# Split first w_in block load into column halves; interleave the low-part computation with the first modulation

A Trainium2 kernel in raw Bass, reviewed for correctness before it was run.

## The reference

~~~python
import jax, jax.numpy as jnp
from jax import lax
import numpy as np
D_MODEL = 1024
BATCH = 1
SEQ = 256
DEPTH = 1
DEC_BATCH = 8
DEC_SEQ = 4
PAST_LEN = 2048
PAGE_SIZE = 128
POOL_WINDOWS = (2, 4, 8, 16)
POOL_GROUPS = 4
POOL_GROUP_DIM = D_MODEL // 8
D_POOL = POOL_GROUPS * POOL_GROUP_DIM
POOL_BUF = 16 - 1
RET_HEADS = 4
RET_DK = D_MODEL // 8
RET_DV = D_MODEL // 4
D_RET_K = RET_HEADS * RET_DK
D_RET_V = RET_HEADS * RET_DV
RET_CHUNK = 128
ROPE_BASE = 10000.0
IN_WIDTHS = (D_POOL, D_RET_K, D_RET_K, D_RET_V, D_RET_V, D_MODEL, D_MODEL)
D_IN = D_POOL + 2 * D_RET_K + 2 * D_RET_V + 2 * D_MODEL
N_EXPERTS = 64
TOP_K = 8
N_GROUPS = 8
TOPK_GROUPS = 4
D_EXPERT = D_MODEL // 4
ROUTED_SCALE = 2.5
N_MOD = 6
EPS = 1e-6
kernel_name = "hybrid_pool_retention_moe_decode_step"
def rmsnorm(x, g):
    xf = x.astype(jnp.float32)
    y = xf * lax.rsqrt(jnp.mean(xf * xf, axis=-1, keepdims=True) + EPS)
    return (y * g.astype(jnp.float32)).astype(x.dtype)
def modulate(h, shift, scale):
    return h * (1 + scale[:, None, :]) + shift[:, None, :]
def split_columns(z):
    outs, off = [], 0
    for w in IN_WIDTHS:
        outs.append(z[..., off:off + w])
        off += w
    return outs
def rotary(x, pos):
    half = x.shape[-1] // 2
    inv = jnp.power(ROPE_BASE, -jnp.arange(half, dtype=jnp.float32) / half)
    ang = pos.astype(jnp.float32)[:, None] * inv[None, :]
    cos = jnp.cos(ang)[None, :, None, :]
    sin = jnp.sin(ang)[None, :, None, :]
    xf = x.astype(jnp.float32)
    x1, x2 = xf[..., :half], xf[..., half:]
    return jnp.concatenate([x1 * cos - x2 * sin, x1 * sin + x2 * cos], axis=-1).astype(x.dtype)
def pool_mix(u_ext, start_pos, L):
    B = u_ext.shape[0]
    uf = u_ext.astype(jnp.float32)
    cs = jnp.concatenate([jnp.zeros((B, 1, D_POOL), jnp.float32), jnp.cumsum(uf, axis=1)], axis=1)
    pos = start_pos + jnp.arange(L, dtype=jnp.int32)
    outs = []
    for gi, w in enumerate(POOL_WINDOWS):
        lo, hi = gi * POOL_GROUP_DIM, (gi + 1) * POOL_GROUP_DIM
        win = cs[:, POOL_BUF + 1:POOL_BUF + 1 + L, lo:hi] - cs[:, POOL_BUF + 1 - w:POOL_BUF + 1 - w + L, lo:hi]
        cnt = jnp.minimum(w, pos + 1).astype(jnp.float32)
        outs.append(win / cnt[None, :, None])
    mean = jnp.concatenate(outs, axis=-1)
    return (mean - uf[:, POOL_BUF:]).astype(u_ext.dtype)
def retention_scan(S0, q, k, v, log_g, chunk):
    B, L, H, _ = q.shape
    nc = L // chunk
    idx = jnp.arange(chunk, dtype=jnp.float32)
    diff = idx[:, None] - idx[None, :]
    causal = diff >= 0
    intra = jnp.where(causal[None], jnp.exp(log_g[:, None, None] * jnp.maximum(diff, 0.0)[None]), 0.0)
    q_dec = jnp.exp(log_g[None, :] * (idx[:, None] + 1.0))
    k_dec = jnp.exp(log_g[None, :] * (chunk - 1.0 - idx[:, None]))
    s_dec = jnp.exp(log_g * chunk)
    def to_chunks(t):
        return t.reshape(B, nc, chunk, *t.shape[2:]).swapaxes(0, 1)
    def step(S, qkv):
        qc, kc, vc = qkv
        qf, kf, vf = qc.astype(jnp.float32), kc.astype(jnp.float32), vc.astype(jnp.float32)
        scores = jnp.einsum('bchd,bmhd->bhcm', qf, kf) * intra[None]
        inner = jnp.einsum('bhcm,bmhe->bche', scores, vf)
        cross = jnp.einsum('bchd,bhde->bche', qf * q_dec[None, :, :, None], S)
        S_new = s_dec[None, :, None, None] * S + jnp.einsum('bchd,bche->bhde', kf * k_dec[None, :, :, None], vf)
        return S_new, inner + cross
    S_fin, o = lax.scan(step, S0, (to_chunks(q), to_chunks(k), to_chunks(v)))
    o = o.swapaxes(0, 1).reshape(B, L, H, -1)
    return o, S_fin
def token_mixer(h, pool_prefix, S0, start_pos, chunk, log_g,
                w_in, w_pool_group, pool_scale, w_branch_pool, w_branch_ret, w_out):
    B, L, _ = h.shape
    u, q, k, v, g, gate_a, gate_b = split_columns(h @ w_in)
    u_ext = jnp.concatenate([pool_prefix.astype(u.dtype), u], axis=1)
    pm = pool_mix(u_ext, start_pos, L)
    pm = jnp.einsum('blgc,gcd->blgd', pm.reshape(B, L, POOL_GROUPS, POOL_GROUP_DIM), w_pool_group)
    pm = pm.reshape(B, L, D_POOL) * pool_scale
    a = pm @ w_branch_pool
    pos = start_pos + jnp.arange(L, dtype=jnp.int32)
    qh = rotary(q.reshape(B, L, RET_HEADS, RET_DK), pos)
    kh = rotary(k.reshape(B, L, RET_HEADS, RET_DK), pos) * (RET_DK ** -0.5)
    vh = v.reshape(B, L, RET_HEADS, RET_DV)
    o, S_new = retention_scan(S0, qh, kh, vh, log_g, chunk)
    o = o * lax.rsqrt(jnp.mean(o * o, axis=-1, keepdims=True) + EPS)
    o = o.reshape(B, L, D_RET_V).astype(h.dtype)
    r = (jax.nn.silu(g) * o) @ w_branch_ret
    merged = jax.nn.sigmoid(gate_a) * a + jax.nn.sigmoid(gate_b) * r
    return merged @ w_out, u_ext[:, -POOL_BUF:], S_new
def moe(h, w_router, b_router, w_exp_gate, w_exp_up, w_exp_down, w_sh_gate, w_sh_up, w_sh_down):
    T = h.shape[0]
    s = jax.nn.sigmoid(h.astype(jnp.float32) @ w_router.astype(jnp.float32))
    sb = s + b_router.astype(jnp.float32)
    grp_score = lax.top_k(sb.reshape(T, N_GROUPS, N_EXPERTS // N_GROUPS), 2)[0].sum(-1)
    _, gidx = lax.top_k(grp_score, TOPK_GROUPS)
    gmask = jax.nn.one_hot(gidx, N_GROUPS, dtype=jnp.float32).sum(1) > 0
    emask = jnp.repeat(gmask, N_EXPERTS // N_GROUPS, axis=1)
    _, eidx = lax.top_k(jnp.where(emask, sb, -jnp.inf), TOP_K)
    sel = jnp.take_along_axis(s, eidx, axis=1)
    wts = sel / jnp.sum(sel, axis=-1, keepdims=True) * ROUTED_SCALE
    gates = jnp.einsum('tke,tk->te', jax.nn.one_hot(eidx, N_EXPERTS, dtype=jnp.float32), wts)
    def expert_step(acc, ew):
        g_e, wg, wu, wd = ew
        hid = jax.nn.silu(h @ wg) * (h @ wu)
        return acc + g_e[:, None] * (hid @ wd).astype(jnp.float32), None
    acc, _ = lax.scan(expert_step, jnp.zeros((T, D_MODEL), jnp.float32),
                      (gates.T, w_exp_gate, w_exp_up, w_exp_down))
    shared = (jax.nn.silu(h @ w_sh_gate) * (h @ w_sh_up)) @ w_sh_down
    return (acc + shared.astype(jnp.float32)).astype(h.dtype)
def setup_inputs(seed: int = 0) -> dict:
    key = jax.random.key(seed)
    ks = jax.random.split(key, 32)
    nrm = jax.random.normal
    f32 = jnp.float32
    inp = {
        "x_prompt": nrm(ks[0], (BATCH, SEQ, D_MODEL), f32),
        "x_sample": nrm(ks[1], (DEC_BATCH, DEC_SEQ, D_MODEL), f32),
        "c_prompt": nrm(ks[2], (BATCH, D_MODEL), f32),
        "c_sample": nrm(ks[3], (DEC_BATCH, D_MODEL), f32),
        "state_pool": nrm(ks[4], (DEPTH, DEC_BATCH, POOL_BUF, D_POOL), f32),
        "state_ret": 0.5 * nrm(ks[5], (DEPTH, DEC_BATCH, RET_HEADS, RET_DK, RET_DV), f32),
        "w_ada": 0.5 * D_MODEL ** -0.5 * nrm(ks[6], (DEPTH, D_MODEL, N_MOD * D_MODEL), f32),
        "b_ada": 0.01 * nrm(ks[7], (DEPTH, N_MOD * D_MODEL), f32),
        "g_norm1": 1.0 + 0.01 * nrm(ks[8], (DEPTH, D_MODEL), f32),
        "w_in": D_MODEL ** -0.5 * nrm(ks[9], (DEPTH, D_MODEL, D_IN), f32),
        "w_pool_group": POOL_GROUP_DIM ** -0.5 * nrm(ks[10], (DEPTH, POOL_GROUPS, POOL_GROUP_DIM, POOL_GROUP_DIM), f32),
        "pool_scale": 1.0 + 0.1 * nrm(ks[11], (DEPTH, D_POOL), f32),
        "w_branch_pool": D_POOL ** -0.5 * nrm(ks[12], (DEPTH, D_POOL, D_MODEL), f32),
        "w_branch_ret": D_RET_V ** -0.5 * nrm(ks[13], (DEPTH, D_RET_V, D_MODEL), f32),
        "w_out": D_MODEL ** -0.5 * nrm(ks[14], (DEPTH, D_MODEL, D_MODEL), f32),
        "g_norm2": 1.0 + 0.01 * nrm(ks[15], (DEPTH, D_MODEL), f32),
        "w_router": D_MODEL ** -0.5 * nrm(ks[16], (DEPTH, D_MODEL, N_EXPERTS), f32),
        "b_router": 0.01 * nrm(ks[17], (DEPTH, N_EXPERTS), f32),
        "w_exp_gate": D_MODEL ** -0.5 * nrm(ks[18], (DEPTH, N_EXPERTS, D_MODEL, D_EXPERT), f32),
        "w_exp_up": D_MODEL ** -0.5 * nrm(ks[19], (DEPTH, N_EXPERTS, D_MODEL, D_EXPERT), f32),
        "w_exp_down": D_EXPERT ** -0.5 * nrm(ks[20], (DEPTH, N_EXPERTS, D_EXPERT, D_MODEL), f32),
        "w_sh_gate": D_MODEL ** -0.5 * nrm(ks[21], (DEPTH, D_MODEL, D_EXPERT), f32),
        "w_sh_up": D_MODEL ** -0.5 * nrm(ks[22], (DEPTH, D_MODEL, D_EXPERT), f32),
        "w_sh_down": D_EXPERT ** -0.5 * nrm(ks[23], (DEPTH, D_EXPERT, D_MODEL), f32),
        "g_final": 1.0 + 0.01 * nrm(ks[24], (D_MODEL,), f32),
    }
    return inp
def reference(x_prompt, x_sample, c_prompt, c_sample, state_pool, state_ret,
              w_ada, b_ada, g_norm1, w_in, w_pool_group, pool_scale, w_branch_pool,
              w_branch_ret, w_out, g_norm2, w_router, b_router, w_exp_gate, w_exp_up,
              w_exp_down, w_sh_gate, w_sh_up, w_sh_down, g_final):
    B, S, D = x_prompt.shape
    DB, DS, _ = x_sample.shape
    log_g = jnp.log(1.0 - jnp.power(2.0, -5.0 - jnp.arange(RET_HEADS, dtype=jnp.float32)))
    xp, xs = x_prompt, x_sample
    pool_p, ret_p, pool_s, ret_s = [], [], [], []
    for l in range(DEPTH):
        mod_p = (c_prompt @ w_ada[l] + b_ada[l]).reshape(B, N_MOD, D)
        mod_s = (c_sample @ w_ada[l] + b_ada[l]).reshape(DB, N_MOD, D)
        mix_w = (log_g, w_in[l], w_pool_group[l], pool_scale[l], w_branch_pool[l], w_branch_ret[l], w_out[l])
        hp = modulate(rmsnorm(xp, g_norm1[l]), mod_p[:, 0], mod_p[:, 1])
        hs = modulate(rmsnorm(xs, g_norm1[l]), mod_s[:, 0], mod_s[:, 1])
        mp, bp, sp = token_mixer(hp, jnp.zeros((B, POOL_BUF, D_POOL), hp.dtype),
                                 jnp.zeros((B, RET_HEADS, RET_DK, RET_DV), jnp.float32),
                                 0, RET_CHUNK, *mix_w)
        ms, bs, ss = token_mixer(hs, state_pool[l], state_ret[l].astype(jnp.float32),
                                 PAST_LEN, DS, *mix_w)
        xp = xp + mod_p[:, 2][:, None, :] * mp
        xs = xs + mod_s[:, 2][:, None, :] * ms
        pool_p.append(bp)
        ret_p.append(sp.astype(x_prompt.dtype))
        pool_s.append(bs)
        ret_s.append(ss.astype(state_ret.dtype))
        hp2 = modulate(rmsnorm(xp, g_norm2[l]), mod_p[:, 3], mod_p[:, 4])
        hs2 = modulate(rmsnorm(xs, g_norm2[l]), mod_s[:, 3], mod_s[:, 4])
        flat = jnp.concatenate([hp2.reshape(B * S, D), hs2.reshape(DB * DS, D)], axis=0)
        f = moe(flat, w_router[l], b_router[l], w_exp_gate[l], w_exp_up[l], w_exp_down[l],
                w_sh_gate[l], w_sh_up[l], w_sh_down[l])
        xp = xp + mod_p[:, 5][:, None, :] * f[:B * S].reshape(B, S, D)
        xs = xs + mod_s[:, 5][:, None, :] * f[B * S:].reshape(DB, DS, D)
    y_prompt = rmsnorm(xp, g_final)
    y_sample = rmsnorm(xs, g_final)
    new_pool_prompt = jnp.stack(pool_p, axis=0)
    new_ret_prompt = jnp.stack(ret_p, axis=0)
    new_pool_sample = jnp.stack(pool_s, axis=0)
    new_ret_sample = jnp.stack(ret_s, axis=0)
    return (y_prompt, y_sample, new_pool_prompt, new_ret_prompt, new_pool_sample, new_ret_sample)
_drawn_inputs = setup_inputs
def setup_inputs(seed=0):
    import zlib
    import numpy as np
    out = dict(_drawn_inputs(seed))
    spreads = {}
    factors = {}
    for name, (base, spread) in spreads.items():
        noise = np.random.default_rng([zlib.crc32(name.encode()), seed]).standard_normal(out[name].shape)
        drawn = base * np.exp(spread * noise) if base else spread * noise
        out[name] = __import__('jax').numpy.asarray(drawn.astype(out[name].dtype))
    for name, factor in factors.items():
        out[name] = (out[name] * factor).astype(out[name].dtype)
    return out
~~~

## The kernel before

This version passed the check below.

Parts that the change does not touch are left out, as marked.

~~~python
from contextlib import ExitStack
import numpy as np
import concourse.bass as bass
from concourse import mybir
ALU = mybir.AluOpType
ACT = mybir.ActivationFunctionType
F32 = mybir.dt.float32
F32R = mybir.dt.float32r
I32 = mybir.dt.int32
AX_X = mybir.AxisListType.X
P = 128
D = 1024
KD = D // P
SEQ, DEC_B, DEC_L = 256, 8, 4
NS = DEC_B * DEC_L
T = SEQ + NS
TOK = [(0, P), (P, P), (SEQ, NS)]
PAST = 2048
WINDOWS = (2, 4, 8, 16)
PB = 15
G = 4
DV = 256
CHUNK = 128
NMOD = 6
NSEQ = 1 + DEC_B
CQ = 32
AC = 4 * 512
E = 64
NG, EG = 8, 8
DE = 256
SCALE_OUT = 2.5
EPS = 1e-6
BC = 512
RING = 3
LOW = -1e30
C_ID, C_SWAP, C_ONES = 0, P, 2 * P
C_COS = 3 * P
C_SIN = C_COS + T
C_INTRA = C_SIN + T
C_QDEC = C_INTRA + G * P
C_INTRAS = C_QDEC + G * (CHUNK + NS)
C_ICNT = C_INTRAS + G * NS
C_KDEC = C_ICNT + G * 16
C_KDECS = C_KDEC + G
C_ROWB = C_KDECS + G
C_UP = C_ROWB + 2
C_SLOT = C_UP + P
C_ENUM = C_SLOT + P
C_OVER = C_ENUM + 1
C_FULL = C_OVER + 40
C_QUAD = C_FULL + 4
C_TIE = C_QUAD + 9
C_TIECOL = C_TIE + E
C_RANK = C_TIECOL + 1
C_CAP = C_RANK + E
NC_COLS = C_TIE
NC_ALL = C_CAP + E
C = 64
KEY0 = 1000.0
FIXED = 4
N_LH = 7
HEAVY = N_LH + 1
LIGHT = 4 * N_LH
MID = E - FIXED - HEAVY - LIGHT
F_LH = FIXED
F_H = F_LH + 5 * N_LH
F_M = F_H + 1
UNIT = {"light": (4, 32), "mid": (2, 64), "heavy": (1, 128)}
MAX_OVER = 36
NCH = E + 40
MIN_Q, MAX_Q = MID // 4, (MID + MAX_OVER) // 4
Z_U, Z_Q, Z_K, Z_G, Z_A, Z_B = 0, 4, 8, 12, 20, 28
NZ = 36
V_ADA, V_G1, V_G2, V_GF, V_PS = 0, 48, 56, 64, 72
NV = 76
# ... lines 76 to 93 left out
def shape_constants():
# ... lines 95 to 100 left out
    pos = np.concatenate([np.arange(SEQ), np.tile(PAST + np.arange(DEC_L), DEC_B)]).astype(f)
# ... lines 102 to 138 left out
def build(nc, consts, x_prompt, x_sample, c_prompt, c_sample, state_pool, state_ret, w_ada, b_ada, g_norm1,
# ... lines 140 to 145 left out
    with ExitStack() as ctx:
        def sb(name, shape):
            return ctx.enter_context(nc.sbuf_tensor(name, shape, F32))
        def sb_r(name, shape):
            return ctx.enter_context(nc.sbuf_tensor(name, shape, F32R))
        def sem(name):
            return ctx.enter_context(nc.semaphore(name))
# ... lines 153 to 164 left out
        def mb(name, shape):
            return mixer.enter_context(nc.sbuf_tensor(name, shape, F32))
        ring = mb("ring", [P, RING, KD * BC])
        split = ExitStack()
        t_hi, t_lo = ([split.enter_context(nc.sbuf_tensor(f"t_{name}{j}", [P, KD, P], F32R)) for j in range(4)]
                      for name in ("hi", "lo"))
        x_hi = split.enter_context(nc.sbuf_tensor("x_hi", [P, KD, T], F32R))
        x_lo = split.enter_context(nc.sbuf_tensor("x_lo", [P, KD, T], F32R))
        split.close()
        S = mb("S", [P, G, DEC_B, DV])
# ... lines 175 to 194 left out
        sh_gu = shared.enter_context(nc.sbuf_tensor("sh_gu", [P, 2, KD, DE], F32))
        sh_dn = shared.enter_context(nc.sbuf_tensor("sh_dn", [P, 2, D], F32))
# ... lines 197 to 214 left out
        ids = ctx.enter_context(nc.sbuf_tensor("ids", [1, NCH], I32))
        nquads = ctx.enter_context(nc.sbuf_tensor("nquads", [1, 2], I32))
        routing = ExitStack()
        def rb(name, shape):
            return routing.enter_context(nc.sbuf_tensor(name, shape, F32))
# ... lines 220 to 238 left out
        gs2 = cT[:, :, 0:NSEQ]
        gs1 = scratch[:, 4620:4620 + KD * NSEQ].rearrange("p (k s) -> p k s", k=KD)
        vrow = scratch[:, 3072:3072 + P]
        crow = scratch[0:NSEQ, 3200:3200 + D]
        prow = sT[:, :, :].rearrange("p u t -> p (u t)")[0:DEC_B * PB, 0:G * P]
        LP, LS = SEQ + PB, DEC_L + PB
        PW = LP + DEC_B * LS
        hflat = hT[:, :, :].rearrange("p k t -> p (k t)")
        pooled = [hflat[:, j * PW:(j + 1) * PW] for j in range(3)]
        ktoks = hflat[:, 1280:1280 + G * P]
        arow_b = hflat[:, 1792:1792 + BC]
        assert 3 * PW <= 1280
        arow = SP0[:, :, :].rearrange("p h e -> p (h e)").rearrange("p (u c) -> p u c", u=2)
        squares = scratch[:, 0:KD * T].rearrange("p (r t) -> p r t", r=KD)
        QW = DEC_B * (NS + DEC_L)
# ... lines 254 to 257 left out
        bank = [ctx.enter_context(nc.psum_tensor(f"bank{i}", [P, 512], F32)) for i in range(8)]
        ready = [sem(f"ready{i}") for i in range(8)]
        free = [sem(f"free{i}") for i in range(8)]
        class Tiles:
            def __init__(self):
                self.n = 0
            def take(self, k=1):
                a = self.n
                self.n += k
                return a if k == 1 else range(a, a + k)
        def bk(ringno, n):
            return ringno * 4 + n % 4
        def fill_wait(pe, r, n, more=0):
            if isinstance(more, int) and n + 4 * more < 4:
                return
            pe.wait_ge(free[bk(r, n)], n // 4 + more)
        def read_wait(eng, r, n, more=0):
            eng.wait_ge(ready[bk(r, n)], n // 4 + 1 + more)
        def drain_wait(eng, r, n, more=0):
            eng.wait_ge(free[bk(r, n)], n // 4 + 1 + more)
        Z, Y = Tiles(), Tiles()
        z_vec = Z.take()
# ... lines 280 to 291 left out
        Z_END = Z.n
        mready = [sem(f"mready{i}") for i in range(8)]
        mfree = [sem(f"mfree{i}") for i in range(8)]
        class Fills:
# ... lines 296 to 301 left out
            def take(self, k=1):
                got = [self.on((self.n + j) % 8) for j in range(k)]
                self.n += k
                return got[0] if k == 1 else got
        M = Fills()
        B_ADA, B_MOD = 0, 1
        B_SIX = (4, 5, 6, 7, 2, 3)
        six = [0]
        def ring_of_six(k=1):
            got = [M.on(B_SIX[(six[0] + j) % 6]) for j in range(k)]
            six[0] += k
            return got[0] if k == 1 else got
        x_scs = ring_of_six()
        x_sc, x_o, x_s1 = [], [], []
# ... lines 316 to 351 left out
        B_GU, B_T, B_C = 0, 1, 2
        B_RING = (3, 4, 5, 6, 7)
# ... lines 354 to 383 left out
        LH, MM = ("light", "heavy"), ("mid", "mid")
# ... lines 385 to 401 left out
        t_quad = Turn(MM, F_M, 4, None)
        assert t_quad.per == per and t_fixed.per == per and t_last.per == per
        t_quad.follow(t_heavy)
        assert t_quad.a_before == [turn_before(f) for f in t_quad.a]
# ... lines 406 to 411 left out
        def at(q, step, base):
            return base if q is None else q * step + base
        def slots_of(kind, s):
            return {"light": (0, 1, 2, 3), "mid": (2 * s, 2 * s + 1), "heavy": (4,)}[kind]
# ... lines 416 to 419 left out
        def later(f, q):
            return f[1] if q is None else q * per[f[0]] + f[1]
        def m_fill_wait(pe, f, q=None):
            if f[1] > 0:
# ... lines 424 to 428 left out
        ld = {k: sem(f"loaded_{k}") for k in ("consts", "x", "small", "pool", "state", "wpg", "router", "tables")}
        ring_in = [sem(f"ring_in{i}") for i in range(RING)]
        stored = sem("stored")
        S_ = {}
        for name in ("eps", "ada_used", "xT_sq", "h1", "rot", "qd_s", "pm", "kbl", "osq", "qblk",
                     "gated", "merged", "x1_sq", "h2", "router_set", "x2_sq", "yT", "gates_s", "yh_s", "sg_s", "xh_s", "y_staged",
                     "tile_hi", "tile_lo", "x_hi", "x_lo",
                     "sel_s", "no_s", "chunks_s", "tables_s", "oh_s", "ohg_s", "zero_s"):
            S_[name] = sem(name)
        dve_chain = sem("dve_chain")
        N_ADA_A, N_UQK, N_V, N_FM, N_ADA_B = 4, 3, 2, 6, 8
        n_v = N_ADA_A
        n_uqk = n_v + N_V
        n_fm = n_uqk + N_UQK
        n_mix = n_fm + N_FM
        n_ada = [n_mix + j for j in (0, 1, 2, 3, 5, 6, 8, 9)]
        n_bp = n_mix + 4
        n_br = [n_mix + 7, n_mix + 10]
        n_wo = [n_mix + 11, n_mix + 12]
        x_last = {n_bp: x_a[-1], n_br[0]: x_r[3], n_br[1]: x_r[7], n_wo[0]: x_m[3], n_wo[1]: x_m[7],
                  n_ada[3]: x_ada[0], n_ada[7]: x_ada[1]}
        ada_count = {j: j + 1 for j in range(3)}
        ada_count.update({n_ada[4 * g + j]: 3 + 3 * g + j + 1 for g in range(2) for j in range(3)})
        N_TILES = 4 * (N_V + N_UQK + N_FM)
        TILES_PER_TURN = 4 * RING
        def raw_tile(t):
            return wblk(N_ADA_A + t // 4)[:, :, t % 4 * P:(t % 4 + 1) * P]
        def slot(n):
            return n % RING
        def wblk(n):
            return ring[:, slot(n), :].rearrange("p (k c) -> p k c", k=KD)
        def arrived(pe, n, more=0):
            pe.wait_ge(ring_in[slot(n)], 16 * (n // RING + 1) + more)
        def slabs(n):
            return ring[:, slot(n), :].rearrange("p (k c) -> p k c", k=2)
        def ada_slabs(g, j):
            return wada.rearrange("(k p) c -> p k c", p=P)[:, 2 * j:2 * j + 2, bass.ds(AC * g, AC)]
        def cols(w, c0):
            return w.rearrange("(k p) c -> p k c", p=P)[:, :, bass.ds(c0, BC)]
        win, wada = w_in[0], w_ada[0]
        gu_in = [sem(f"gu_in{j}") for j in range(5)]
        dn_in = [sem(f"dn_in{j}") for j in range(5)]
        shared_in = [sem(f"shared_in{j}") for j in range(2)]
        def strided(ap):
            return ap.rearrange("p (q k) -> p k q", k=KD)
        def grouped(ap, c):
            return ap.rearrange("p (k q) -> p k q", k=KD)[:, :, 64 * c:64 * c + 64]
        rat = [0]
        def part(n):
            rat[0] += n
            return rwork[:, rat[0] - n:rat[0]]
        def by_token(n):
            return part(3 * n).rearrange("p (t e) -> p t e", t=3)
        sc_s, sc_b, sc_m, sc_r, gates, sel, keys = (by_token(E) for _ in range(7))
        gtop = part(3 * NG * 8).rearrange("p (t g e) -> p t g e", t=3, g=NG)
        gsc, grep = by_token(12), by_token(12)
        gsort, gmask, gfill, etop = (by_token(8) for _ in range(4))
# ... lines 486 to 493 left out
        N_FRONT_STORES = 1 + 2 + 1 + G
# ... lines 495 to 499 left out
        def _(sp):
# ... lines 501 to 507 left out
            sp.dma_start(vrow[V_GF:V_GF + 8, :], g_final.rearrange("(r c) -> r c", c=P)).then_inc(ld["small"], 16)
            def used(n):
                if n == N_ADA_A - 1:
                    read_wait(sp, 0, z_ara[0])
                if n in x_last:
                    m_read_wait(sp, x_last[n])
                if n in ada_count:
                    sp.wait_ge(S_["ada_used"], ada_count[n])
                if N_ADA_A <= n < n_mix:
                    sp.wait_ge(S_["tile_lo"], 4 * (n - N_ADA_A + 1))
            def stream(n, src):
                if n >= RING:
                    used(n - RING)
                sp.dma_start(slabs(n) if n < N_ADA_A or n in n_ada else wblk(n), src)\
                  .then_inc(ring_in[slot(n)], 16)
            def load_gate_up(dst, wg, wu, arrive):
                sp.dma_start(dst[:, 0, :, :], wg).then_inc(arrive, 16)
                sp.dma_start(dst[:, 1, :, :], wu).then_inc(arrive, 16)
            def routed(e):
                return (w_exp_gate[0, bass.ds(e, 1)].rearrange("a (p k) f -> p (a k) f", p=P),
                        w_exp_up[0, bass.ds(e, 1)].rearrange("a (p k) f -> p (a k) f", p=P),
                        w_exp_down[0, bass.ds(e, 1)].rearrange("a (p f) d -> p (a f) d", p=P))
            for j in range(N_ADA_A):
                stream(j, ada_slabs(0, j))
            sp.dma_start(cst[:, C_COS:NC_COLS], consts[:, C_COS:NC_COLS]).then_inc(ld["consts"], 16)
            sp.dma_start(prow, state_pool[0].rearrange("b r c -> (b r) c")).then_inc(ld["pool"], 16)
            for j in range(N_V):
                stream(n_v + j, cols(win, BC * (N_UQK + j)))
            for j in range(N_UQK):
                stream(n_uqk + j, cols(win, BC * j))
            sp.dma_start(wpg[:, :, :], w_pool_group[0].rearrange("g c d -> c g d")).then_inc(ld["wpg"], 16)
            sp.dma_start(wrt[:, :, :], w_router[0].rearrange("(k p) e -> p k e", p=P)).then_inc(ld["router"], 16)
            sp.dma_start(brow[:, :], bcast(b_router[0], 0, P)).then_inc(ld["router"], 16)
            for j in range(N_FM):
                stream(n_fm + j, cols(win, BC * (N_UQK + N_V + j)))
            sp.dma_start(new_pool_sample[0, :, 0:PB - DEC_L, :], state_pool[0, :, DEC_L:PB, :]).then_inc(stored, 16)
            def ada_stream(j):
                stream(n_ada[j], ada_slabs(1 + j // 4, j % 4))
            ada_stream(0)
            ada_stream(1)
            read_wait(sp, 0, z_fm[-1])
            sp.wait_ge(S_["tile_lo"], N_TILES)
            for h in range(G):
                sp.dma_start(S[:, h, :, :], state_ret[0, :, h].rearrange("b d e -> d b e")).then_inc(ld["state"], 16)
            ada_stream(2)
            ada_stream(3)
            used(n_bp - RING)
            sp.dma_start(ring[:, slot(n_bp), :].rearrange("p (k c) -> p k c", k=G),
                         w_branch_pool[0].rearrange("(k p) c -> p k c", p=P)).then_inc(ring_in[slot(n_bp)], 16)
            for n in z_tail:
                drain_wait(sp, 0, n)
            sp.dma_start(new_pool_prompt[0, 0], ptail[0:PB, 0, :]).then_inc(stored, 16)
# ... lines 560 to 562 left out
            ada_stream(5)
            stream(n_br[0], cols(w_branch_ret[0], 0))
            m_drain_wait(sp, x_s1[G - 1])
            sp.dma_start(new_ret_prompt[0, 0].rearrange("h d e -> d h e"), SP0[:, :, :]).then_inc(stored, 16)
            ada_stream(6)
            ada_stream(7)
            stream(n_br[1], cols(w_branch_ret[0], BC))
            m_read_wait(sp, x_hn[G - 1])
            m_read_wait(sp, x_ss[G - 1][3])
# ... lines 572 to 574 left out
            for j in range(2):
                stream(n_wo[j], cols(w_out[0], BC * j))
            for h in range(G):
                for n in x_ss[h]:
# ... lines 579 to 646 left out
            for c in range(2):
                sp.wait_ge(S_["y_staged"], 3 * (c + 1))
                cc = slice(c * BC, (c + 1) * BC)
                sp.dma_start(y_prompt[0].rearrange("(t p) d -> p t d", p=P)[:, :, cc], ystage[:, 0:2, cc])\
                  .then_inc(stored, 16)
                sp.dma_start(y_sample.rearrange("b l d -> (b l) d")[:, cc], ystage[0:NS, 2, cc]).then_inc(stored, 16)
            sp.wait_ge(stored, 16 * (N_FRONT_STORES + 4))
        @block.tensor
        def _(pe):
# ... lines 656 to 659 left out
            def sums(r, n, rows, arrive=None):
                fill_wait(pe, r, n)
                for k, row in enumerate(rows):
                    if arrive is not None:
                        pe.wait_ge(arrive, k + 1)
                    last = pe.matmul(out(r, n)[:, 0:T], ones, row, start=(k == 0), stop=(k == len(rows) - 1))
                done(last, r, n)
            def ada(n0, z, y, between=None):
# ... lines 668 to 673 left out
                for g in range(len(z)):
                    fill_wait(pe, 0, z[g])
                    for j in range(4):
                        n = n0 + 4 * g + j
                        arrived(pe, n)
                        for kk in range(2):
                            k = 2 * j + kk
                            for c in range(4):
                                last = pe.matmul(out(0, z[g])[c * CQ:(c + 1) * CQ, :], cT[:, k, :],
                                                 slabs(n)[:, kk, c * BC:(c + 1) * BC], start=(k == 0), stop=(k == KD - 1))
                        if j < 3:
                            last.then_inc(S_["ada_used"], 1)
                        if j == 1 and between is not None:
                            between()
                    done(last, 0, z[g])
                    if g > 0:
                        turn(g - 1)
                turn(len(z) - 1)
            def feature_major(z0, w, srcT, kt=KD, nf=4, more=0):
                for f in range(nf):
                    fill_wait(pe, 0, z0 + f, more)
                    for k in range(kt):
                        last = pe.matmul(out(0, z0 + f)[:, 0:T], w[:, k, f * P:(f + 1) * P], srcT[:, k, :],
# ... lines 697 to 715 left out
            def four_times(o, row):
                for r in range(4):
                    last = pe.matmul(o[r * NS:(r + 1) * NS, :], row, ident, start=True, stop=True)
                return last
            def projected(z, t, more=0):
                fill_wait(pe, 0, z, more)
                pe.wait_ge(S_["tile_lo"], t + 1 + more * 4)
                for k in range(KD):
                    if t == 0:
# ... lines 725 to 732 left out
            for j in range(8):
                fill_wait(pe, 0, z_swap[j])
                drain_wait(pe, 0, z_uqk[4 + j])
                done(pe.matmul(out(0, z_swap[j])[:, 0:T], swap, zT[:, Z_Q + j, :], start=True, stop=True), 0, z_swap[j])
            for j in range(N_V):
                for t, (t0, w) in enumerate(TOK):
                    n = z_v[3 * j + t]
                    fill_wait(pe, 0, n)
                    for f in range(4):
                        row = zT[:, Z_G + 4 * j + f, t0:t0 + w]
                        if t < 2:
                            last = pe.transpose(out(0, n)[0:w, f * P:(f + 1) * P], row, ident)
                        else:
                            last = four_times(out(0, n)[:, f * P:(f + 1) * P], row)
                    done(last, 0, n)
# ... lines 748 to 759 left out
            for t, (t0, w) in enumerate(TOK):
                fill_wait(pe, 0, z_kt[t])
                for h in range(G):
                    row = zT[:, Z_K + h, t0:t0 + w]
                    if t < 2:
                        last = pe.transpose(out(0, z_kt[t])[0:w, h * P:(h + 1) * P], row, ident)
                    else:
                        last = four_times(out(0, z_kt[t])[:, h * P:(h + 1) * P], row)
                done(last, 0, z_kt[t])
            with pe.Fori(0, N_FM // RING) as i:
                for j in range(TILES_PER_TURN):
                    projected(z_fm[j], 20 + j, i * 3)
# ... lines 772 to 775 left out
            def slab(j):
                g, n = j // 4, n_ada[j]
                if j % 4 == 0:
                    m_fill_wait(pe, x_ada[g])
                arrived(pe, n)
                for kk in range(2):
                    k = 2 * (j % 4) + kk
                    for c in range(4):
                        last = pe.matmul(mout(x_ada[g])[c * CQ:(c + 1) * CQ, :], cT[:, k, :],
                                         slabs(n)[:, kk, c * BC:(c + 1) * BC], start=(k == 0), stop=(k == KD - 1))
                if j % 4 < 3:
                    last.then_inc(S_["ada_used"], 1)
                else:
                    filled(last, x_ada[g])
            def turn_rows(g):
# ... lines 791 to 813 left out
            for h in range(G + 1):
                if h < G:
                    n = x_sc[h]
                    m_fill_wait(pe, n)
                    for t in range(2):
                        tt = slice(t * P, (t + 1) * P)
                        pe.matmul(mout(n)[:, tt], zT[:, Z_K + h, tt], zT[:, Z_Q + h, tt], start=True, stop=True)
                    filled(pe.matmul(mout(n)[:, SEQ:SEQ + DV], ktok[:, 0, h * P:(h + 1) * P], v[:, 0, h * DV:(h + 1) * DV],
# ... lines 822 to 875 left out
            def state_update(h):
                for n in x_ss[h]:
                    m_fill_wait(pe, n)
                for j in range(2):
                    for r in range(4):
                        rows = slice(r * NS, (r + 1) * NS)
                        last = pe.matmul(mout(x_ss[h][r])[:, j * DV:(j + 1) * DV], kblk[rows, j, h * P:(h + 1) * P],
                                         v[rows, 2, h * DV:(h + 1) * DV], start=True, stop=True)
                        if j == 1:
                            filled(last, x_ss[h][r])
            arrived(pe, n_bp)
            for n in x_pg:
                m_drain_wait(pe, n)
            wbp = ring[:, slot(n_bp), :].rearrange("p (k c) -> p k c", k=G)
            pe.wait_ge(S_["kbl"], 1)
            for half in range(2):
                features(x_a[4 * half:4 * half + 4], wbp[:, :, half * BC:(half + 1) * BC], hT, kt=G)
                for h in (2 * half, 2 * half + 1):
                    state_update(h)
# ... lines 895 to 897 left out
            for j in range(2):
                arrived(pe, n_br[j])
                features(x_r[4 * j:4 * j + 4], wblk(n_br[j]), zT[:, Z_G:Z_G + KD, :])
                if j == 0:
                    slab(6)
# ... lines 903 to 905 left out
            for j in range(2):
                arrived(pe, n_wo[j])
                features(x_m[4 * j:4 * j + 4], wblk(n_wo[j]), zT[:, Z_A:Z_A + KD, :])
            m_fill_wait(pe, x_n2)
            for k in range(KD):
# ... lines 911 to 941 left out
            for t, (t0, w) in enumerate(TOK):
                for b in range(t + 1):
                    last = pe.matmul(mout(m_rank)[0:w, t * E:(t + 1) * E], (up if b == t else ones)[0:TOK[b][1], 0:w],
                                     sel[0:TOK[b][1], b, :], start=(b == 0), stop=(b == t))
            filled(last, m_rank)
# ... lines 947 to 977 left out
            for n, rows in ((m_keyc, keyT), (m_gatec, gateT)):
                m_fill_wait(pe, n)
                for t, (t0, w) in enumerate(TOK):
                    w = 2 * NS if t == 2 and n == m_keyc else w
                    o = mout(n)[0:w, t * NCH:(t + 1) * NCH]
                    last = pe.matmul(o, rows[:, t0:t0 + w], selc[:, :], start=True, stop=(n != m_keyc))
# ... lines 984 to 1002 left out
            def expert_turn(turn, n_next, q=None):
                for s, kind in enumerate(turn.kinds):
# ... lines 1005 to 1018 left out
                    filled(last, turn.g[s])
                    if turn.c_before[s] is not None:
                        for n in turn.c_before[s]:
                            m_drain_wait(pe, n, q)
# ... lines 1023 to 1043 left out
                    for f in range(2):
                        for c in range(2):
                            for u in range(ne):
                                last = pe.matmul(mout(turn.c[s][c])[u * ns:(u + 1) * ns, :], hidT[:, f, u * ns:(u + 1) * ns],
                                                 w_dn[js[u]][:, f, c * BC:(c + 1) * BC], start=(f == 0), stop=(f == 1))
                            if f == 1:
                                filled(last, turn.c[s][c])
# ... lines 1051 to 1081 left out
        @block.scalar
        def _(act):
            def copy(dst, src, **kw):
                return act.activation(dst, src, ACT.Copy, **kw)
            def src(r, n):
                return bank[bk(r, n)]
            def freed(ins, r, n):
                ins.then_inc(free[bk(r, n)], 1)
            def root(r, n, mean_of, dst):
                read_wait(act, r, n)
                act.wait_ge(S_["eps"], 1)
                freed(act.activation(dst, src(r, n)[:, 0:T], ACT.Sqrt, scale=1.0 / mean_of, bias=eps_col[:, 0:1]), r, n)
            def ada_rows(z):
                for g, n in enumerate(z):
                    read_wait(act, 0, n)
                    freed(copy(arow[:, g, :], src(0, n)[:, :]), 0, n)
            for k in range(KD):
                read_wait(act, 0, z_x[k])
                freed(copy(xT[:, k, :], src(0, z_x[k])[:, 0:T]), 0, z_x[k])
            root(0, z_n1, D, rstd[:, :])
            ada_rows(z_ara)
            def tile_high(t, turn=0):
                if t % 4 == 0:
                    arrived(act, N_ADA_A + t // 4, turn * 16)
                copy(t_hi[t % 4][:, :, :], raw_tile(t)).then_inc(S_["tile_hi"], 1)
            tile_high(0)
            for k in range(KD):
                act.wait_ge(S_["h1"], k + 1)
                copy(x_hi[:, k, :], hT[:, k, :]).then_inc(S_["x_hi"], 1)
            for t in range(1, 4):
                tile_high(t)
            for t, n in enumerate([*z_vt, *z_uqk]):
                read_wait(act, 0, n)
                freed(copy(zT[:, Z_G + t if t < 8 else Z_U + t - 8, :], src(0, n)[:, 0:T]), 0, n)
                tile_high(t + 4)
            for j in range(N_V):
                for t, (t0, w) in enumerate(TOK):
                    n = z_v[3 * j + t]
                    read_wait(act, 0, n)
                    w = P if t == 2 else w
                    freed(copy(v[0:w, t, j * BC:(j + 1) * BC], src(0, n)[0:w, :]), 0, n)
            read_wait(act, 0, z_pool)
            freed(copy(stT[:, :, :].rearrange("p g r -> p (g r)"), src(0, z_pool)[:, 0:480]), 0, z_pool)
            for t, w in enumerate([PB, NS]):
                read_wait(act, 0, z_tail[t])
                freed(copy(ptail[0:w, t, :], src(0, z_tail[t])[0:w, :]), 0, z_tail[t])
            for j, n in enumerate(z_fm):
                read_wait(act, 0, n)
                freed(act.activation(zT[:, Z_G + j, :], src(0, n)[:, 0:T], ACT.Silu if j < 8 else ACT.Sigmoid), 0, n)
                if 24 + j < N_TILES:
                    tile_high(24 + j)
# ... lines 1133 to 1174 left out
            for t, (t0, w) in enumerate(TOK):
                for c in range(2):
                    n = m_hx[2 * t + c]
                    m_read_wait(act, n)
                    dst = grouped(xh[:, t, :] if t < 2 else xs[0:NS, :], c)
                    copy(dst, strided(msrc(n)[0:w, :])).then_inc(S_["yh_s"], 1)
            for k in range(KD):
# ... lines 1182 to 1187 left out
            def expert_turn(turn, n_next, q=None):
                for s in range(len(turn.kinds)):
# ... lines 1190 to 1197 left out
                    for c in range(2):
                        n = turn.c[s][c]
                        m_read_wait(act, n, q)
                        act.activation(yh[:, c * BC:(c + 1) * BC], msrc(n)[:, :], ACT.Copy, scale=gslot[buf][:, 0:1])\
                           .then_inc(S_["yh_s"], 1)
            for c in range(4):
# ... lines 1204 to 1214 left out
            for c in range(2):
                for t, (t0, w) in enumerate(TOK):
                    n = m_y[3 * c + t]
                    m_read_wait(act, n, turns)
                    copy(ystage[0:w, t, c * BC:(c + 1) * BC], msrc(n)[0:w, :]).then_inc(S_["y_staged"], 1)
        @block.vector
        def _(dve):
            chain = [0]
            def link(ins):
                chain[0] += 1
                ins.then_inc(dve_chain, 1)
                dve.wait_ge(dve_chain, chain[0])
            def src(r, n):
                return bank[bk(r, n)]
            def freed(ins, r, n):
                ins.then_inc(free[bk(r, n)], 1)
            def toks(ap):
                return ap.rearrange("p k (b l) -> p k b l", b=DEC_B)
            def normed():
                link(dve.reciprocal(rstd[:, :], rstd[:, :]))
                link(dve.tensor_tensor(hT[:, :, :], xT[:, :, :], bcast(rstd[:, :], 1, KD), ALU.mult))
            def modulation_scale(gs, g_at, scale):
                link(dve.scalar_tensor_tensor(gs[:, :, :], modT[:, scale:scale + KD, :], 1.0,
                                              bcast(vecT[:, g_at:g_at + KD], 2, NSEQ), ALU.add, ALU.mult))
            def modulate(gs, shift, modulated):
                hs = toks(hT[:, :, SEQ:T])
                link(dve.tensor_tensor(hs, hs, bcast(gs[:, :, 1:NSEQ], 3, DEC_L), ALU.mult))
                dve.tensor_tensor(hs, hs, bcast(modT[:, shift:shift + KD, 1:NSEQ], 3, DEC_L), ALU.add)
                for k in range(KD):
                    dve.tensor_scalar(hT[:, k, 0:SEQ], hT[:, k, 0:SEQ], gs[:, k, 0:1], modT[:, shift + k, 0:1],
                                      ALU.mult, ALU.add).then_inc(modulated, 1)
            def mod_rows(rows_at, g):
                by_block = lambda ap: ap.rearrange("p (c f) s -> p c f s", c=4)
                rows = slice(16 * g, 16 * g + 16)
                return dve.tensor_tensor(by_block(modT[:, rows, :]),
                                         rows_at[:, :].rearrange("p (f c s) -> p c f s", f=4, c=4)[:, :, :, 0:NSEQ],
                                         by_block(bcast(vecT[:, V_ADA + 16 * g:V_ADA + 16 * g + 16], 2, NSEQ)), ALU.add)
            dve.memset(eps_col[:, :], EPS).then_inc(S_["eps"], 1)
            dve.memset(cT[:, :, NSEQ:CQ], 0.0)
            read_wait(dve, 0, z_vec)
            link(dve.tensor_copy(vecT[:, :], src(0, z_vec)[:, 0:NV]))
            freed(dve.tensor_copy(cT[:, :, 0:NSEQ], src(0, z_vec)[:, P:P + KD * NSEQ].rearrange("p (k s) -> p k s", s=NSEQ)),
                  0, z_vec)
            for k in range(KD):
                drain_wait(dve, 0, z_x[k])
                dve.tensor_tensor(zT[:, k, :], xT[:, k, :], xT[:, k, :], ALU.mult).then_inc(S_["xT_sq"], 1)
            drain_wait(dve, 0, z_n1)
            normed()
            read_wait(dve, 1, y_moda[0])
            freed(mod_rows(src(1, y_moda[0]), 0), 1, y_moda[0])
            drain_wait(dve, 1, y_moda[0])
            modulation_scale(gs1, V_G1, KD)
            modulate(gs1, 0, S_["h1"])
            def tile_low(t, turn=0):
                dve.wait_ge(S_["tile_hi"], turn * TILES_PER_TURN + (t + 1))
                dve.tensor_tensor(t_lo[t % 4][:, :, :], raw_tile(t), t_hi[t % 4][:, :, :].bitcast(F32), ALU.subtract)\
                   .then_inc(S_["tile_lo"], 1)
            tile_low(0)
            for k in range(KD):
                dve.wait_ge(S_["x_hi"], k + 1)
                dve.tensor_tensor(x_lo[:, k, :], hT[:, k, :], x_hi[:, k, :].bitcast(F32), ALU.subtract)\
                   .then_inc(S_["x_lo"], 1)
            for t in range(1, 24):
                tile_low(t)
            dve.wait_ge(ld["consts"], 32)
            rt = qd[:, :, :].rearrange("p h c -> p (h c)")
            for j in range(8):
                q = zT[:, Z_Q + j, :]
                read_wait(dve, 0, z_swap[j])
                dve.tensor_tensor(rt[:, 0:T], q, cst[:, C_COS:C_COS + T], ALU.mult)
                freed(dve.tensor_tensor(rt[:, T:2 * T], src(0, z_swap[j])[:, 0:T], cst[:, C_SIN:C_SIN + T], ALU.mult),
                      0, z_swap[j])
                drain_wait(dve, 0, z_swap[j])
                dve.tensor_tensor(q, rt[:, 0:T], rt[:, T:2 * T], ALU.add).then_inc(S_["rot"], 1)
                dve.wait_ge(S_["rot"], j + 1)
            for h in range(G):
                w = C_QDEC + h * (CHUNK + NS)
                dve.tensor_tensor(qd[:, h, :], zT[:, Z_Q + h, CHUNK:T], cst[:, w:w + CHUNK + NS], ALU.mult)\
                   .then_inc(S_["qd_s"], 1)
            for t, (t0, w) in enumerate(TOK):
                read_wait(dve, 0, z_kt[t])
                w = P if t == 2 else w
                dst, dec = (ktok[:, t, :], C_KDEC) if t < 2 else (ktoks, C_KDECS)
                last = dve.tensor_tensor(dst.rearrange("p (h d) -> p h d", h=G),
                                         src(0, z_kt[t])[0:w, :].rearrange("p (h d) -> p h d", h=G),
                                         bcast(cst[0:w, dec:dec + G], 2, P), ALU.mult)
                freed(last, 0, z_kt[t])
# ... lines 1302 to 1330 left out
            for t in range(24, N_TILES):
                tile_low(t)
                if t in (29, 32, 35, 38):
                    pool_group((t - 29) // 3)
# ... lines 1335 to 1424 left out
            normed()
            modulate(gs2, 3 * KD, S_["h2"])
            dve.wait_ge(stored, 16 * N_FRONT_STORES)
            dve.memset(sc_s[:, :, :], 0.5).then_inc(S_["router_set"], 1)
# ... lines 1429 to 1515 left out
            for t, (t0, w) in enumerate(TOK):
                for c in range(2):
                    n = m_hx[2 * t + c]
                    m_read_wait(dve, n)
                    dve.wait_ge(S_["yh_s"], 2 * t + c + 1)
                    hi, lo = (xh[:, t, :], xl[:, t, :]) if t < 2 else (xs[0:NS, :], xs[NS:2 * NS, :])
                    mfreed(dve.tensor_tensor(grouped(lo, c), strided(msrc(n)[0:w, :]),
                                             grouped(hi, c).bitcast(F32), ALU.subtract), n)
# ... lines 1524 to 1530 left out
            for n, dst in ((m_keyc, keyc), (m_gatec, gatec)):
                m_read_wait(dve, n)
                dve.tensor_copy(dst[:, 0:2, :].rearrange("p t c -> p (t c)"), msrc(n)[:, 0:2 * NCH])
                w = 2 * NS if n == m_keyc else NS
                mfreed(dve.tensor_copy(dst[0:w, 2, :], msrc(n)[0:w, 2 * NCH:3 * NCH]), n)
            m_drain_wait(dve, m_keyc)
            m_drain_wait(dve, m_gatec)
            def one_hot(turn, kinds, entry, before):
                if before is not None:
                    dve.wait_ge(S_["ohg_s"], before)
                if kinds == MM:
                    parts = [(0, 4, 64)]
                else:
                    parts = [(s * P, *UNIT[kind]) for s, kind in enumerate(kinds)]
                e = 0
# ... lines 1546 to 1618 left out
_INS = ["x_prompt", "x_sample", "c_prompt", "c_sample", "state_pool", "state_ret", "w_ada", "b_ada", "g_norm1",
        "w_in", "w_pool_group", "pool_scale", "w_branch_pool", "w_branch_ret", "w_out", "g_norm2", "w_router",
        "b_router", "w_exp_gate", "w_exp_up", "w_exp_down", "w_sh_gate", "w_sh_up", "w_sh_down", "g_final"]
_OUTS = [(1, SEQ, D), (DEC_B, DEC_L, D), (1, 1, PB, 512), (1, 1, G, P, DV), (1, DEC_B, PB, 512), (1, DEC_B, G, P, DV)]
def kernel(**inputs):
# ... lines 1624 to 1627 left out
    args = [nc.dram_tensor("consts", arrays["consts"].shape, F32, kind="ExternalInput").ap()]
    for name in _INS:
        arrays[f"in_{name}"] = np.ascontiguousarray(inputs[name])
        args.append(nc.dram_tensor(f"in_{name}", arrays[f"in_{name}"].shape, F32, kind="ExternalInput").ap())
    for i, shape in enumerate(_OUTS):
        args.append(nc.dram_tensor(f"out_{i}", shape, F32, kind="ExternalOutput").ap())
# ... lines 1634 to 1637 left out
~~~

## The change

The change shortens the path from the adaLN projection to the first `w_in` products. The first value block `n_v` is loaded as two column halves, so ScalarE can start splitting tiles 0 and 1 once the first half is in, and waits for the second half only at tile 2. The constants and pool-state loads move behind both value blocks. On VectorE, `tile_low(0)` and the `x_lo` rows now run inside the modulation loop, each row one step behind the modulated row it needs.

~~~diff
--- before.py
+++ after.py
@@ -457,9 +457,10 @@
             return n % RING
         def wblk(n):
             return ring[:, slot(n), :].rearrange("p (k c) -> p k c", k=KD)
         def arrived(pe, n, more=0):
-            pe.wait_ge(ring_in[slot(n)], 16 * (n // RING + 1) + more)
+            halves_of_first = 16 if slot(n) == slot(n_v) and n > n_v else 0
+            pe.wait_ge(ring_in[slot(n)], 16 * (n // RING + 1) + halves_of_first + more)
         def slabs(n):
             return ring[:, slot(n), :].rearrange("p (k c) -> p k c", k=2)
         def ada_slabs(g, j):
             return wada.rearrange("(k p) c -> p k c", p=P)[:, 2 * j:2 * j + 2, bass.ds(AC * g, AC)]
@@ -528,12 +529,16 @@
                         w_exp_up[0, bass.ds(e, 1)].rearrange("a (p k) f -> p (a k) f", p=P),
                         w_exp_down[0, bass.ds(e, 1)].rearrange("a (p f) d -> p (a f) d", p=P))
             for j in range(N_ADA_A):
                 stream(j, ada_slabs(0, j))
+            used(n_v - RING)
+            for c in range(2):
+                cc = slice(c * BC // 2, (c + 1) * BC // 2)
+                sp.dma_start(wblk(n_v)[:, :, cc], cols(win, BC * N_UQK)[:, :, cc]).then_inc(ring_in[slot(n_v)], 16)
+            for j in range(1, N_V):
+                stream(n_v + j, cols(win, BC * (N_UQK + j)))
             sp.dma_start(cst[:, C_COS:NC_COLS], consts[:, C_COS:NC_COLS]).then_inc(ld["consts"], 16)
             sp.dma_start(prow, state_pool[0].rearrange("b r c -> (b r) c")).then_inc(ld["pool"], 16)
-            for j in range(N_V):
-                stream(n_v + j, cols(win, BC * (N_UQK + j)))
             for j in range(N_UQK):
                 stream(n_uqk + j, cols(win, BC * j))
             sp.dma_start(wpg[:, :, :], w_pool_group[0].rearrange("g c d -> c g d")).then_inc(ld["wpg"], 16)
             sp.dma_start(wrt[:, :, :], w_router[0].rearrange("(k p) e -> p k e", p=P)).then_inc(ld["router"], 16)
@@ -1102,8 +1107,10 @@
             ada_rows(z_ara)
             def tile_high(t, turn=0):
                 if t % 4 == 0:
                     arrived(act, N_ADA_A + t // 4, turn * 16)
+                if t == 2:
+                    arrived(act, n_v, 16)
                 copy(t_hi[t % 4][:, :, :], raw_tile(t)).then_inc(S_["tile_hi"], 1)
             tile_high(0)
             for k in range(KD):
                 act.wait_ge(S_["h1"], k + 1)
@@ -1235,15 +1242,17 @@
                 link(dve.tensor_tensor(hT[:, :, :], xT[:, :, :], bcast(rstd[:, :], 1, KD), ALU.mult))
             def modulation_scale(gs, g_at, scale):
                 link(dve.scalar_tensor_tensor(gs[:, :, :], modT[:, scale:scale + KD, :], 1.0,
                                               bcast(vecT[:, g_at:g_at + KD], 2, NSEQ), ALU.add, ALU.mult))
-            def modulate(gs, shift, modulated):
+            def modulate(gs, shift, modulated, then=None):
                 hs = toks(hT[:, :, SEQ:T])
                 link(dve.tensor_tensor(hs, hs, bcast(gs[:, :, 1:NSEQ], 3, DEC_L), ALU.mult))
                 dve.tensor_tensor(hs, hs, bcast(modT[:, shift:shift + KD, 1:NSEQ], 3, DEC_L), ALU.add)
                 for k in range(KD):
                     dve.tensor_scalar(hT[:, k, 0:SEQ], hT[:, k, 0:SEQ], gs[:, k, 0:1], modT[:, shift + k, 0:1],
                                       ALU.mult, ALU.add).then_inc(modulated, 1)
+                    if then is not None:
+                        then(k)
             def mod_rows(rows_at, g):
                 by_block = lambda ap: ap.rearrange("p (c f) s -> p c f s", c=4)
                 rows = slice(16 * g, 16 * g + 16)
                 return dve.tensor_tensor(by_block(modT[:, rows, :]),
@@ -1263,18 +1272,23 @@
             read_wait(dve, 1, y_moda[0])
             freed(mod_rows(src(1, y_moda[0]), 0), 1, y_moda[0])
             drain_wait(dve, 1, y_moda[0])
             modulation_scale(gs1, V_G1, KD)
-            modulate(gs1, 0, S_["h1"])
             def tile_low(t, turn=0):
                 dve.wait_ge(S_["tile_hi"], turn * TILES_PER_TURN + (t + 1))
                 dve.tensor_tensor(t_lo[t % 4][:, :, :], raw_tile(t), t_hi[t % 4][:, :, :].bitcast(F32), ALU.subtract)\
                    .then_inc(S_["tile_lo"], 1)
-            tile_low(0)
-            for k in range(KD):
+            def row_low(k):
                 dve.wait_ge(S_["x_hi"], k + 1)
                 dve.tensor_tensor(x_lo[:, k, :], hT[:, k, :], x_hi[:, k, :].bitcast(F32), ALU.subtract)\
                    .then_inc(S_["x_lo"], 1)
+            def lows(k):
+                if k == 1:
+                    tile_low(0)
+                if k > 0:
+                    row_low(k - 1)
+            modulate(gs1, 0, S_["h1"], lows)
+            row_low(KD - 1)
             for t in range(1, 24):
                 tile_low(t)
             dve.wait_ge(ld["consts"], 32)
             rt = qd[:, :, :].rearrange("p h c -> p (h c)")
~~~

## The check

The check is the build for the chip, then a run in the instruction-level simulator with its race detector on. The run must end, and the outputs must be finite and agree with the reference within bounds. The ways it can end:

A. it passes
B. a data race: two accesses to the same memory (SBUF, PSUM or DRAM) that nothing orders, a PSUM bank conflict among them
C. a semaphore race: a wait that different increments can meet, or an increment or clear that is not ordered with a wait and can change what the wait sees
D. deadlock or hang: instructions wait on each other for ever, whether the build finds the cycle, the simulator stops, or the run times out
E. NaN or inf turns up in an output or on the way
F. wrong values: finite, but they differ from the reference by more than the check allows
G. a read of memory that was never written or still holds another tile's data, or an access out of bounds
H. the build refuses the kernel: no space, an operand or instruction that the hardware rules do not allow, or a check of the builder such as low-precision accumulation
I. the chip stops the program with an error

## The review, before the run

**Ring semaphore of slot 1 (least trust).** `n_v` is 4, so its slot is 4 % 3 = 1.
- Block 1 brings `ring_in[1]` to 16. `used(n_v - RING)` waits for `ada_used` >= 2, and PE reaches that only after `arrived(pe, 1)`. The first 16 are therefore settled before the halves are issued.
- The two halves are then issued back to back on SP. Both end in `.then_inc(ring_in[slot(n_v)], 16)`, and nothing waits between them.
- ScalarE's `tile_high(0)` calls `arrived(act, N_ADA_A, 0)`. Since `n > n_v` is false for block 4, it waits for 16*(1+1) + 0 = 32.
- The author reads 32 as "first half landed". Two DMAs in flight can add up to 32 more, and the wait needs 16 of them.

The Trainium skill's page "DMA: Bandwidth & Descriptors" says a DMA's 16 counts come from up to 16 engines that finish independently. It also says two DMAs in flight on one semaphore can fill each other's count, and that issue from one queue does not order completion. Eight counts from each half also make 32. `copy(t_hi[0], raw_tile(0))` could then read columns 0:128 of the block before they have all landed. Tile 1 has no further wait and has the same exposure.

The old code never had this. One slot had one load in flight, because `stream(n)` calls `used(n - RING)` first. Another visible split load, `ld["consts"]`, issues its second part after `stream(3)` has waited for PE's first slab, which is long after the first part was needed. A wait that two unordered increments can meet is a semaphore race, even if the simulated completions happen to arrive in order. Two semaphores, or a wait for 48 before tile 0, would remove it.

**Totals on slot 1.** The wait at `t == 2` is 32 + 16 = 48, the full count. Blocks 7, 10, 13, 16 wait for 64, 80, 96, 112, which matches one extra 16. Block 7 is issued after `tile_lo` >= 4, hence after the wait for 48. Slots 0 and 2 are unchanged. Safe.

**Half shapes.** Columns 0:256 and 256:512 of `[128, 8, 512]` hold tiles 0–1 and 2–3. Source and destination shapes agree. VectorE's `raw_tile` reads follow `tile_hi`, so they inherit ScalarE's arrival waits.

**SP order.** `consts` and `prow` now follow `stream(5)`, which waits for `ada_used` >= 3. The visible second-constants wait is late, at `dve.wait_ge(ld["consts"], 32)`, and the pool transpose is consumed after the value tiles. The `between()` hook in `ada` is not shown. It would deadlock only if it needed one of these two loads; the norm work it most likely holds needs only the early constants and `x`.

**VectorE and ScalarE handshake.** At k = 1, `tile_low(0)` needs `tile_hi` >= 1. ScalarE gives that before it waits for any `h1`. `row_low(k - 1)` needs `x_hi` >= k, which needs `h1` >= k, already issued. The last row runs after the loop. That makes eight `x_lo` increments, with no cycle.

**Same-engine reads of `hT`.** `row_low` reads rows VectorE has just written. The order passes through `h1`, ScalarE and `x_hi`, as before. The sample-column add precedes the first `h1` increment, also as before.

**Aliases.** `x_lo` is now written while `gs1` is still read. `t_hi` and `t_lo` take 32 KiB, the size of `S`. If `scratch` follows `S`, `x_hi` and `x_lo` cover its columns 0:4608, and `gs1` starts at 4620. `vrow` and `crow` lie under `x_lo`, but were transposed and read long before. The declarations are hidden, so this is likely safe rather than proven.

**PSUM and numerics.** No bank, dtype or arithmetic changes.

Chances: A 22%, B 6%, C 65%, D 3%, E 0.5%, F 1.5%, G 1%, H 0.7%, I 0.3%.

Forecast: C.

## The result

The version failed with a semaphore race.

~~~text
SemaphoreRace: Activation (I-3501) waits for semaphore $141 ring_in1 >= 32, which can be met by SP (I-68) (incremented it to 32) and also by SP (I-69) (incremented it to 48): on hardware the wait may pass after either.
~~~

## The repair

A later version passed the same check. Against the failing version:

~~~diff
--- before.py
+++ after.py
@@ -422,18 +422,19 @@
         def m_fill_wait(pe, f, q=None):
             if f[1] > 0:
                 pe.wait_ge(mfree[f[0]], later(f, q))
         def m_read_wait(eng, f, q=None):
             eng.wait_ge(mready[f[0]], later((f[0], f[1] + 1), q))
         def m_drain_wait(eng, f, q=None):
             eng.wait_ge(mfree[f[0]], later((f[0], f[1] + 1), q))
         ld = {k: sem(f"loaded_{k}") for k in ("consts", "x", "small", "pool", "state", "wpg", "router", "tables")}
         ring_in = [sem(f"ring_in{i}") for i in range(RING)]
+        first_in = [sem(f"first_in{c}") for c in range(2)]
         stored = sem("stored")
         S_ = {}
         for name in ("eps", "ada_used", "xT_sq", "h1", "rot", "qd_s", "pm", "kbl", "osq", "qblk",
                      "gated", "merged", "x1_sq", "h2", "router_set", "x2_sq", "yT", "gates_s", "yh_s", "sg_s", "xh_s", "y_staged",
                      "tile_hi", "tile_lo", "x_hi", "x_lo",
                      "sel_s", "no_s", "chunks_s", "tables_s", "oh_s", "ohg_s", "zero_s"):
             S_[name] = sem(name)
         dve_chain = sem("dve_chain")
         N_ADA_A, N_UQK, N_V, N_FM, N_ADA_B = 4, 3, 2, 6, 8
@@ -452,20 +453,22 @@
         N_TILES = 4 * (N_V + N_UQK + N_FM)
         TILES_PER_TURN = 4 * RING
         def raw_tile(t):
             return wblk(N_ADA_A + t // 4)[:, :, t % 4 * P:(t % 4 + 1) * P]
         def slot(n):
             return n % RING
         def wblk(n):
             return ring[:, slot(n), :].rearrange("p (k c) -> p k c", k=KD)
         def arrived(pe, n, more=0):
-            halves_of_first = 16 if slot(n) == slot(n_v) and n > n_v else 0
-            pe.wait_ge(ring_in[slot(n)], 16 * (n // RING + 1) + halves_of_first + more)
+            if n == n_v:
+                pe.wait_ge(first_in[0], 16)
+            else:
+                pe.wait_ge(ring_in[slot(n)], 16 * (n // RING + (n < n_v or slot(n) != slot(n_v))) + more)
         def slabs(n):
             return ring[:, slot(n), :].rearrange("p (k c) -> p k c", k=2)
         def ada_slabs(g, j):
             return wada.rearrange("(k p) c -> p k c", p=P)[:, 2 * j:2 * j + 2, bass.ds(AC * g, AC)]
         def cols(w, c0):
             return w.rearrange("(k p) c -> p k c", p=P)[:, :, bass.ds(c0, BC)]
         win, wada = w_in[0], w_ada[0]
         gu_in = [sem(f"gu_in{j}") for j in range(5)]
         dn_in = [sem(f"dn_in{j}") for j in range(5)]
@@ -527,19 +530,19 @@
             def routed(e):
                 return (w_exp_gate[0, bass.ds(e, 1)].rearrange("a (p k) f -> p (a k) f", p=P),
                         w_exp_up[0, bass.ds(e, 1)].rearrange("a (p k) f -> p (a k) f", p=P),
                         w_exp_down[0, bass.ds(e, 1)].rearrange("a (p f) d -> p (a f) d", p=P))
             for j in range(N_ADA_A):
                 stream(j, ada_slabs(0, j))
             used(n_v - RING)
             for c in range(2):
                 cc = slice(c * BC // 2, (c + 1) * BC // 2)
-                sp.dma_start(wblk(n_v)[:, :, cc], cols(win, BC * N_UQK)[:, :, cc]).then_inc(ring_in[slot(n_v)], 16)
+                sp.dma_start(wblk(n_v)[:, :, cc], cols(win, BC * N_UQK)[:, :, cc]).then_inc(first_in[c], 16)
             for j in range(1, N_V):
                 stream(n_v + j, cols(win, BC * (N_UQK + j)))
             sp.dma_start(cst[:, C_COS:NC_COLS], consts[:, C_COS:NC_COLS]).then_inc(ld["consts"], 16)
             sp.dma_start(prow, state_pool[0].rearrange("b r c -> (b r) c")).then_inc(ld["pool"], 16)
             for j in range(N_UQK):
                 stream(n_uqk + j, cols(win, BC * j))
             sp.dma_start(wpg[:, :, :], w_pool_group[0].rearrange("g c d -> c g d")).then_inc(ld["wpg"], 16)
             sp.dma_start(wrt[:, :, :], w_router[0].rearrange("(k p) e -> p k e", p=P)).then_inc(ld["router"], 16)
             sp.dma_start(brow[:, :], bcast(b_router[0], 0, P)).then_inc(ld["router"], 16)
@@ -1103,19 +1106,19 @@
             for k in range(KD):
                 read_wait(act, 0, z_x[k])
                 freed(copy(xT[:, k, :], src(0, z_x[k])[:, 0:T]), 0, z_x[k])
             root(0, z_n1, D, rstd[:, :])
             ada_rows(z_ara)
             def tile_high(t, turn=0):
                 if t % 4 == 0:
                     arrived(act, N_ADA_A + t // 4, turn * 16)
                 if t == 2:
-                    arrived(act, n_v, 16)
+                    act.wait_ge(first_in[1], 16)
                 copy(t_hi[t % 4][:, :, :], raw_tile(t)).then_inc(S_["tile_hi"], 1)
             tile_high(0)
             for k in range(KD):
                 act.wait_ge(S_["h1"], k + 1)
                 copy(x_hi[:, k, :], hT[:, k, :]).then_inc(S_["x_hi"], 1)
             for t in range(1, 4):
                 tile_high(t)
             for t, n in enumerate([*z_vt, *z_uqk]):
                 read_wait(act, 0, n)
~~~

## Which parts matter

Each of these was run through the same check:

- only the part of the repair at lines 431 to 431 (from `stored = sem("stored")`) of the failing version: failed with a semaphore race, as before
- the repair without its part at lines 461 to 462 (from `halves_of_first = 16 if slot(n) == slot(n_v) and n > n_v else 0`) of the failing version: deadlocked ("DeadlockException: Deadlock detected! / simulate(): machine quiescent with 29 timeline(s) still parked — deadlock: /   core 0 I-3501: parked on SemWait { wait: SyncWait { sync_type: semaphore, id: 141, ant_name: Some("ring_in1"), wait_mode: sem_ge_imm, wait_value: Some(32), wait_reg: None }, receive_overhead_ns: 8 }")
- the repair without its part at lines 536 to 536 (from `sp.dma_start(wblk(n_v)[:, :, cc], cols(win, BC * N_UQK)[:, :, cc]).the`) of the failing version: deadlocked ("DeadlockException: Deadlock detected! / simulate(): machine quiescent with 29 timeline(s) still parked — deadlock: /   core 0 I-3501: parked on SemWait { wait: SyncWait { sync_type: semaphore, id: 143, ant_name: Some("first_in0"), wait_mode: sem_ge_imm, wait_value: Some(16), wait_reg: None }, receive_overhead_ns: 8 }")
- the repair without its part at lines 1112 to 1112 (from `arrived(act, n_v, 16)`) of the failing version: failed with a data race ("RaceCondition: Single-core race (core 0) / READ(ring) without proper synchronization with prior op WRITE(ring) that updates first_in1 to 16, but this READ only waited on first_in1 >= 0. The prior op is SDMA packets on HWDGE queue of SP (qSPDynamicHW) engines 0,1,2,3,4,5,6,7,8,9,10,11,12,13,14,15 (#15 on engine 0). / Prior Instruction I-69 :  SP DMACopy out=[dt.float32@ring_set+4352:[[12288, 128], [512, 8], [1, 256]]] in=[dt.float32@in_w_in_set+1792:[[5632, 128], [720896, 8], [1, 256]]] queue=qSPDynamicHW mode=Copy oob_is_err=True cce_op=AluOpType.bypass ")

## Why

**The fault.** Both column halves of block `n_v` are loaded with `.then_inc(ring_in[slot(n_v)], 16)`. ScalarE then uses an intermediate value of that one semaphore to mean "the first half is in".

`n_v` is 4, so `slot(n_v)` is 4 % 3 = 1 and the semaphore is `ring_in1`. Block 1 has already brought it to 16. `used(n_v - RING)` makes SP wait until PE has consumed block 1, so those 16 are settled.

SP then issues the two halves with no wait between them. For block 4, `n > n_v` is false, so `halves_of_first` is 0. `tile_high(0)` therefore waits for 16 * (4 // 3 + 1) = 32, starting from 16.

Either half alone supplies the missing 16. The simulator saw I-68 bring the count to 32 and I-69 bring it to 48, and it reports that I-3501 could have passed after either. I-69 is the second half. In the run of the repair without the line at 1112, I-69 is printed with source offset 1792. That is 3 * 512 + 256, the second 256 columns.

If I-69 finishes first, the copies of tiles 0 and 1 may read columns whose load has not landed. The wait for 48 at `t == 2` is different: only both halves together reach 48, and the message does not name it.

**The repair.** `first_in` is a pair of semaphores, one per half. A count of 16 on `first_in[0]` can come only from the first half, and a count of 16 on `first_in[1]` only from the second. The ambiguity is gone, so this is a cure and not a way to quiet the checker. ScalarE still starts on the first half early.

The parts belong together, as the runs show:
- **The declaration alone** changes nothing. The same semaphore race is reported.
- **Without the new `arrived`**, the halves no longer touch `ring_in1`, yet I-3501 still waits there for 32 and the run deadlocks. By the code, that wait stands before the copy of tile 0. The next load on slot 1, block 7, stands on SP behind `used(4)`, which needs `tile_lo` >= 4. Those counts come from VectorE, and each needs a `tile_hi` that ScalarE has not given.
- **Without the new increment on the loads**, nothing raises `first_in0`. I-3501 is parked there at 16.
- **Without the new wait at tile 2**, `arrived(act, n_v, 16)` under the new definition only waits for `first_in[0]` again. Nobody waits for the second half, and the read of `ring` races with I-69.

Measured against the formula of the kernel before the change, the new one in `arrived` also drops one 16 for later blocks on slot 1; against the failing version it drops 32. Block 4 no longer counts there, so block 7 waits for 32, made up of blocks 1 and 7.

**What has nothing to do with it.** The repair leaves three things as they were: the later place of the `consts` and `prow` loads, the `then` hook in `modulate`, and the interleaved `tile_low` and `row_low`. The repaired version passes with all of them.

**What is not settled.** The message names one fault. No run shows the output values of the failing version, nor a case where I-69 really finished first. Waiting for 48 before tile 0 would also remove the ambiguity by the arithmetic, at the cost of the early start; not run.

## On a chip

It can do harm on a chip: the wait for 32 may pass before the first half has fully landed, and ScalarE would then split bytes left in slot 1 by block 1 as if they were `w_in`. This rests on the Trainium skill's page "DMA: Bandwidth & Descriptors", which says that two DMAs in flight on one semaphore can fill each other's count and reports stale reads on trn2 from this. How often it would strike this kernel is not shown.

## The review in hindsight

The review named the fault and the letter. The deciding step was to compute the wait with real numbers and compare it with what could be in flight: "Two DMAs in flight can add up to 32 more, and the wait needs 16 of them." It did not accept SP issue order as completion order, and it showed why the old ring was safe, since `stream(n)` calls `used(n - RING)` first. The message gives the same numbers: a wait for 32, met by increments to 32 and 48.

It also weighed the side issues and said where hidden code left them unproven. The repaired version passes with the new SP order and the VectorE interleaving, which the review had called safe or had held against no line. Its first remedy, two semaphores, is the repair; the second, a wait for 48, was not run. No real flaw stands out.

## What to carry to other kernels

When one load is split into several DMAs, check whether any wait aims at a value between the old total and the new total of their shared semaphore. If both parts can be in flight, such a value does not tell which part has landed, even when one queue issues them in order. Where both parts can be in flight, give each part that is waited for separately its own semaphore. Then move every increment, wait and later count together: the partial repairs here ended in the same semaphore race, in deadlock or in a data race.
